# A change to a kernel

A Trainium2 kernel in raw Bass. Each change is traced through the code before it is run; then its result is given, and at the end why.

## The inputs

From the reference program:

~~~python
D_MODEL = 1024
BATCH = 1
SEQ = 1024
DEPTH = 1
CHUNK = 64
D_MIX = D_MODEL
M_HEADS = 4
M_WIDTH = D_MIX // 2
M_HEAD_DIM = M_WIDTH // M_HEADS
CONV_K = 4
A_HEADS = 4
A_WIDTH = D_MIX - M_WIDTH
A_VDIM = A_WIDTH // A_HEADS
A_QKDIM = A_VDIM // 2
D_IN = 4 * M_WIDTH + 2 * M_HEADS + 3 * A_WIDTH
N_BUCKETS = 32
MAX_DISTANCE = 128
Q_BLOCK = 128
N_EXPERTS = 32
TOP_K = 4
D_FF = D_MODEL
SWIGLU_LIMIT = 7.0
SWIGLU_ALPHA = 1.702
EXPERT_BLOCK = 128
EPS = 1e-5
kernel_name = "hybrid_mlstm_diffattn_moe_block"
_drawn_inputs = setup_inputs
def setup_inputs(seed: int = 0) -> dict:
    key = jax.random.key(seed)
    ks = jax.random.split(key, 24)
    f32 = jnp.float32
    nrm = lambda k, s, sc: jax.random.normal(k, s, f32) * sc
    gate_b = jnp.concatenate([
        nrm(ks[5], (DEPTH, M_HEADS), 0.1),
        3.0 + 3.0 * jax.random.uniform(ks[6], (DEPTH, M_HEADS), f32)], axis=-1)
    return {
        "x": jax.random.normal(ks[0], (BATCH, SEQ, D_MODEL), f32),
        "rel_bias": nrm(ks[1], (N_BUCKETS, A_HEADS), 0.5),
        "norm1_g": 1.0 + nrm(ks[2], (DEPTH, D_MODEL), 0.02),
        "w_in": nrm(ks[3], (DEPTH, D_MODEL, D_IN), D_MODEL ** -0.5),
        "conv_w": nrm(ks[4], (DEPTH, CONV_K, 2 * M_WIDTH), CONV_K ** -0.5),
        "conv_b": nrm(ks[7], (DEPTH, 2 * M_WIDTH), 0.01),
        "gate_b": gate_b,
        "mlstm_norm_g": 1.0 + nrm(ks[8], (DEPTH, M_WIDTH), 0.02),
        "lam_q1": nrm(ks[9], (DEPTH, A_QKDIM), 0.1),
        "lam_k1": nrm(ks[10], (DEPTH, A_QKDIM), 0.1),
        "lam_q2": nrm(ks[11], (DEPTH, A_QKDIM), 0.1),
        "lam_k2": nrm(ks[12], (DEPTH, A_QKDIM), 0.1),
        "diff_norm_g": 1.0 + nrm(ks[13], (DEPTH, A_VDIM), 0.02),
        "w_out": nrm(ks[14], (DEPTH, D_MIX, D_MODEL), D_MIX ** -0.5),
        "norm2_g": 1.0 + nrm(ks[15], (DEPTH, D_MODEL), 0.02),
        "router_w": nrm(ks[16], (DEPTH, D_MODEL, N_EXPERTS), D_MODEL ** -0.5),
        "router_b": nrm(ks[17], (DEPTH, N_EXPERTS), 0.01),
        "w_gu": nrm(ks[18], (DEPTH, N_EXPERTS, D_MODEL, 2 * D_FF), D_MODEL ** -0.5),
        "b_gu": nrm(ks[19], (DEPTH, N_EXPERTS, 2 * D_FF), 0.01),
        "w_down": nrm(ks[20], (DEPTH, N_EXPERTS, D_FF, D_MODEL), D_FF ** -0.5),
        "b_down": nrm(ks[21], (DEPTH, N_EXPERTS, D_MODEL), 0.01),
        "final_g": 1.0 + nrm(ks[22], (D_MODEL,), 0.02),
    }
def setup_inputs(seed=0):
    import zlib
    import numpy as np
    out = dict(_drawn_inputs(seed))
    spreads = {}
    factors = {'conv_b': 3.311, 'lam_k1': 4.294, 'b_gu': 8.0, 'b_down': 8.0, 'final_g': 2.824}
    for name, (base, spread) in spreads.items():
        noise = np.random.default_rng([zlib.crc32(name.encode()), seed]).standard_normal(out[name].shape)
        drawn = base * np.exp(spread * noise) if base else spread * noise
        out[name] = __import__('jax').numpy.asarray(drawn.astype(out[name].dtype))
    for name, factor in factors.items():
        out[name] = (out[name] * factor).astype(out[name].dtype)
    return out
~~~

## The kernel

This version passes the check below. Parts that the changes do not touch are left out, as marked.

~~~python
from contextlib import ExitStack
import numpy as np
import concourse.bass as bass
from concourse import mybir
F32 = mybir.dt.float32
F32R = mybir.dt.float32r
I32 = mybir.dt.int32
U32 = mybir.dt.uint32
ACT = mybir.ActivationFunctionType
ALU = mybir.AluOpType
X = mybir.AxisListType.X
P = 128
SEQ = 1024
D_MODEL = 1024
NT = SEQ // P
KT = D_MODEL // P
HEADS = 4
HD = 128
QKD = 64
CONV_K = 4
N_BUCKETS = 32
MAX_DISTANCE = 128
CHUNK = 64
N_REL = 3 * P - 1
# ... lines 25 to 28 left out
N_EXPERTS = 32
TOP_K = 4
D_FF = 1024
LIMIT = 7.0
ALPHA = 1.702
HEAD_CHAIN = 200
ds = bass.ds
class Steps:
    def __init__(self, sem, per=1, credit=0):
        self.sem, self.per, self.credit = sem, per, credit
    def at(self, turn, k):
        return turn * self.per + (self.credit + k)
class Chain:
    def __init__(self, per=0):
        self.per, self.base, self.n = per, 0, 0
    def turn(self, i):
        self.base, self.n = i * self.per, 0
    def next(self):
        self.n += 1
        return self.base + self.n
# ... lines 49 to 80 left out
    at, n = {}, 0
    for k, v in c.items():
        at[k] = (n, n + v.shape[1])
# ... lines 84 to 90 left out
def setup(nc, k):
# ... lines 92 to 115 left out
    with ExitStack() as c:
        table = c.enter_context(nc.sbuf_tensor("table", [N_BUCKETS, HEADS], F32))
        tabs = c.enter_context(nc.sbuf_tensor("tabs", [N_BUCKETS, HEADS, P], F32))
        rows = c.enter_context(nc.sbuf_tensor("rows", [P, HEADS, N_REL], F32))
# ... lines 120 to 154 left out
        def _(dve):
# ... lines 156 to 174 left out
            dve.tensor_copy(k.far[:, :], rows[:, :, 0]).then_inc(setup_chain, 1)
# ... lines 176 to 180 left out
            for h in range(HEADS):
                dve.tensor_tensor(k.near[:, h, P:], k.near[:, h, P:], k.c["chunk"], ALU.add).then_inc(setup_chain, 1)
                dve.wait_ge(setup_chain, step.next())
def norm_and_turn(nc, k):
    S = k.steps
    HALF = NT // 2
    x_loaded = [S(f"tile_loaded{t}", 16) for t in range(NT)]
# ... lines 188 to 195 stand in the diff
    low = S("u_low", NT)
    with ExitStack() as c:
        sb = lambda n, s, d=F32: c.enter_context(nc.sbuf_tensor(n, s, d))
        xt = sb("xt", [P, NT, D_MODEL])
# ... lines 200 to 212 left out
        def _(act):
            def root_means(g):
# ... lines 215 to 222 left out
                nc.scalar.activation(ms[:, at], ssq[:, at], ACT.Sqrt, scale=1.0 / D_MODEL,
                                     bias=k.eps[:, 0:1]).then_inc(mean_eps.sem, 1)
# ... lines 225 to 230 left out
        def _(dve):
            def scale(g):
# ... lines 233 to 266 left out
def token_projections(nc, k):
    S = k.steps
    GROUPS = 3
    HALF = HEADS * HD // 2
# ... lines 271 to 273 left out
    made = S("tok_made", 2 * NT, credit=1)
# ... lines 275 to 288 left out
    with ExitStack() as c:
        sb = lambda n, s, d=F32: c.enter_context(nc.sbuf_tensor(n, s, d))
        raw = [sb(f"wt_raw{p}", [P, KT, HALF]) for p in range(2)]
        wh = [sb(f"wt_h{p}", [P, KT, HALF], F32R) for p in range(2)]
        wl = [sb(f"wt_l{p}", [P, KT, HALF], F32R) for p in range(2)]
# ... lines 294 to 305 left out
        acc = [c.enter_context(nc.psum_tensor(f"acc{n}", [P, HEADS, HD], F32)) for n in range(4)]
# ... lines 307 to 465 left out
def heads(nc, k):
    S = k.steps
# ... lines 468 to 494 left out
    mean_eps = S("head_mean", 2)
    rstd_ready = S("head_rstd", 2)
# ... lines 497 to 504 left out
    ASCALE = float(QKD) ** -0.5
    with ExitStack() as c:
        sb = lambda n, s, d=F32: c.enter_context(nc.sbuf_tensor(n, s, d))
        raw = [sb(f"wc_raw{p}", [P, KT, P]) for p in range(2)]
        wh = [sb(f"wc_h{p}", [P, KT, P], F32R) for p in range(2)]
        wl = [sb(f"wc_l{p}", [P, KT, P], F32R) for p in range(2)]
# ... lines 511 to 536 left out
        big = [c.enter_context(nc.psum_tensor(f"big{p}", [P, SEQ], F32)) for p in range(2)]
# ... lines 538 to 625 left out
                    pe.transpose(k_ps, kT[:, at], k.c["ident"]).then_inc(sk.sem, 1)
# ... lines 627 to 734 left out
        def _(dve):
# ... lines 736 to 740 left out
            with dve.Fori(0, HEADS) as h:
# ... lines 742 to 747 left out
                def conv(j):
# ... lines 749 to 755 left out
                    for n in range(1, CONV_K):
                        ins = dve.scalar_tensor_tensor(out=cy[:, :], in0=src[:, n:n + SEQ], scalar=w(n),
# ... lines 758 to 771 left out
                for t in range(NT):
                    ins = dve.scalar_tensor_tensor(out=ee[:, t, :], in0=big[0][:, t * P:(t + 1) * P],
# ... lines 774 to 875 left out
class Kit:
    def __init__(self, nc, ctx, d, const_at):
        self.nc, self.ctx, self.d, self.const_at = nc, ctx, d, const_at
        self.passed = self.sem("waits_passed")
    def sb(self, name, shape, dt=F32):
        return self.ctx.enter_context(self.nc.sbuf_tensor(name, shape, dt))
    def sem(self, name):
        return self.ctx.enter_context(self.nc.semaphore(name))
    def steps(self, name, per=1, credit=0):
        return Steps(self.sem(name), per, credit)
def front(nc, k):
# ... lines 887 to 889 left out
    with ExitStack() as c:
        sb = lambda n, s, d=F32: c.enter_context(nc.sbuf_tensor(n, s, d))
# ... lines 892 to 899 left out
        norm_and_turn(nc, k)
        k.tok = sb("tok", [P, NT, 3, HEADS, VW])
# ... lines 902 to 915 stand in the diff
    w_loaded = [S(f"wo_loaded{n}", 16) for n in range(KT // 2)]
    small_loaded = S("route_tables_loaded", 16)
# ... lines 918 to 924 stand in the diff
    m_high = S("mix_high", 2, credit=2)
    m_low = S("mix_low", 2, credit=2)
    o_made = S("out_made", 2, credit=2)
    h_ready = S("h_ready", 2, credit=2)
    squares = S("h_squares", 2)
    root = S("h_root", 2)
    rstd_ready = S("h_rstd", 2, credit=2)
# ... lines 932 to 948 left out
    items = k.sem("items_chain")
# ... lines 950 to 952 left out
    with ExitStack() as c:
        sb = lambda n, s, d=F32: c.enter_context(nc.sbuf_tensor(n, s, d))
# ... lines 955 to 958 left out
        wh = sb("wo_h", [P, KT, D_MODEL], F32R)
        wl = sb("wo_l", [P, KT, D_MODEL], F32R)
# ... lines 961 to 963 left out
        blank = sb("blank", [P, 4 * P], I32)
# ... lines 965 to 982 left out
        mask = sb("mask", [P, N_EXPERTS])
        macc = sb("macc", [P, N_EXPERTS])
        base = sb("base", [P, 1, N_EXPERTS])
        sf = sb("sf", [P, TOP_K])
# ... lines 987 to 993 stand in the diff
        t_ps = ps("t_ps", [P, KT, P])
        l_ps = ps("l_ps", [P, 512])
        r_ps = ps("r_ps", [P, 512])
        block = c.enter_context(nc.Block())
        E = N_EXPERTS
        def is_last(i):
            return isinstance(i, int) and i == LAST
        def first(i, p):
# ... lines 1002 to 1008 left out
        def _(sp):
# ... lines 1010 to 1014 left out
            def load_x(i, p):
                sp.dma_start(ht[p][:, :], x_tiles[ds(2 * i + p, 1)].rearrange("o p d -> (o p) d")).then_inc(x_loaded[p].sem, 16)
# ... lines 1017 to 1025 left out
            sp.dma_start(rb[:, :], k.d["router_b"].partition_broadcast(P)).then_inc(small_loaded.sem, 16)
            for q in range(2):
                for n in range(3):
# ... lines 1029 to 1036 stand in the diff
                for p in two:
                    if not is_last(i):
# ... lines 1039 to 1042 left out
                    sp.dma_start(k.h_dram[at, :], ht[p][:, :]).then_inc(stored[p].sem, 16)
                    sp.dma_start(k.u2_dram[at, :], ut[p][:, :]).then_inc(stored[p].sem, 16)
# ... lines 1045 to 1061 left out
        def _(act):
# ... lines 1063 to 1068 left out
            def mean_square(i, p):
# ... lines 1070 to 1076 left out
                nc.scalar.activation(sm[p][:, 1:2], sm[p][:, 0:1], ACT.Sqrt, scale=1.0 / D_MODEL,
                                     bias=k.eps[:, 0:1]).then_inc(root.sem, 1)
# ... lines 1079 to 1154 left out
        def _(dve):
# ... lines 1156 to 1189 left out
            def pair(i):
                step.turn(i)
                for p in two:
# ... lines 1193 to 1209 left out
                    for n in range(TOP_K):
                        ins = dve.tensor_scalar(oh[:, n, :], k.c["expert"], f8[:, n:n + 1], None, ALU.is_equal)
# ... lines 1212 to 1221 left out
                    for n in range(TOP_K):
                        dve.tensor_scalar(pair_of[p][:, n, 1:2].bitcast(F32), e4[:, n:n + 1], es[:, 1:2], None, ALU.mult)
                        ins = dve.tensor_copy(pair_of[p][:, n, 0:1], tokf[:, :])
# ... lines 1225 to 1229 left out
            for n in range(KT):
                dve.wait_ge(w_high.sem, w_high.at(n, 1))
                dve.tensor_tensor(wl[:, n, :], raw(n), wh[:, n, :], ALU.subtract).then_inc(w_low.sem, 1)
# ... lines 1233 to 1239 left out
            made = Chain()
            dve.memset(it[:, :], 1.0).then_inc(items, 1)
            dve.wait_ge(items, made.next())
# ... lines 1243 to 1253 stand in the diff
            dve.tensor_copy(iv[:, 3 * ITEMS:], it[:, 4:5]).then_inc(items, 1)
            dve.wait_ge(items, made.next())
            dve.wait_ge(item_mm, 2)
            dve.tensor_copy(it[:, 6:7], r_ps[0:E, 0:1]).then_inc(items, 1)
            dve.wait_ge(items, made.next())
            dve.tensor_tensor(it[:, 7:8], it[:, 6:7], it[:, 4:5], ALU.subtract).then_inc(items, 1)
            dve.wait_ge(items, made.next())
            index = k.c["index"][0:E, :]
            a, b, r = iw[:, 0:ITEMS], iw[:, ITEMS:2 * ITEMS], iw[:, 2 * ITEMS:]
            v = [iv[:, n * ITEMS:(n + 1) * ITEMS] for n in range(3)]
            dve.tensor_scalar(a, index, it[:, 7:8], None, ALU.is_ge).then_inc(items, 1)
            dve.wait_ge(items, made.next())
            dve.tensor_scalar(b, index, it[:, 6:7], None, ALU.is_lt).then_inc(items, 1)
# ... lines 1267 to 1273 stand in the diff
            dve.tensor_scalar(it[:, 5:6], k.c["self"][0:E, :], float(SEQ), None, ALU.mult).then_inc(items, 1)
            dve.wait_ge(items, made.next())
            dve.tensor_scalar(b, r, it[:, 5:6], None, ALU.add).then_inc(items, 1)
            dve.wait_ge(items, made.next())
            dve.tensor_tensor(v[1], b, a, ALU.mult).then_inc(items, 1)
# ... lines 1279 to 1287 stand in the diff
            dve.tensor_copy(k.items[:, :], l_ps[0:1, 0:3 * ITEMS + 1]).then_inc(items, 1)
            dve.wait_ge(items, made.next())
# ... lines 1290 to 1295 stand in the diff
                if n:
                    pool.wait_ge(b_parts.sem, b_parts.at(0, n))
                pool.tensor_copy(k.bias[hi, n * 1024:(n + 1) * 1024], b_raw[n][hi, :])
                pool.tensor_copy(b_hi[lo, :], b_raw[n][lo, :]).then_inc(b_high.sem, 1)
                pool.wait_ge(b_high.sem, b_high.at(0, n + 1))
# ... lines 1301 to 1307 stand in the diff
                    pool.sem_inc(k.passed, 1)
                    for n in range(TOP_K):
                        pool.indirect_dma_start(
                            out=k.slot_table, out_offset=bass.IndirectOffsetOnAxis(ap=si[p][:, n:n + 1].bitcast(U32), axis=0),
                            in_=pair_of[p][:, n, :], in_offset=None).then_inc(scattered[p].sem, 16)
                    pool.wait_ge(scattered[p].sem, scattered[p].at(i, 64))
                    pool.sem_inc(pairs_sent.sem, 1)
# ... lines 1315 to 1342 stand in the diff
        ps = lambda n, s: c.enter_context(nc.psum_tensor(n, s, F32))
        bias, raw = k.bias, k.raw
# ... lines 1345 to 1367 stand in the diff
            steps = l_split_pool if on_pool else l_split
            before = sum((c in POOL_CHUNKS) == on_pool for c in range(own + 1))
            return steps.sem, steps.at(i, turns * steps.per + before)
        @block.sync
        def _(sp):
            def chunk(i, e, ch):
                sp.wait_ge(*low_done(i, ch - RAW))
                sp.dma_start(raw[ch % RAW][:, :, :], k.d["w_experts"][ds(e, 1), ch % CH].rearrange("o p k n -> (o p) k n")
                             ).then_inc(raw_loaded[ch % RAW].sem, 16)
            items = count(sp)
            with sp.Fori(0, items) as i:
# ... lines 1379 to 1381 left out
                e = sp.value_load(k.items[0:1, ds(i + 1, 1)], min_val=0, max_val=N_EXPERTS - 1)
                for ch in range(CH, CH + RAW):
                    chunk(i, e, ch)
            for s in range(RAW):
# ... lines 1386 to 1404 stand in the diff
                               ALU.subtract).then_inc(l_split_pool.sem, 1)
# ... lines 1406 to 1443 stand in the diff
                with eng.If(both > 0):
                    body(i, 2)
                with eng.Else():
                    body(i, 1)
# ... lines 1448 to 1459 stand in the diff
                for b in range(blocks):
                    for n in range(2):
                        last = pe.transpose(a_ps[:, b, n, :], av[g % 2][:, b, n * P:(n + 1) * P], k.c["ident"])
                last.then_inc(act_turned.sem, 1)
            def products(i, ch, blocks):
                g, half = GROUP_OF[ch], HALF_OF[ch]
                if half == 0:
                    if g < 2:
                        pe.wait_ge(y_read.sem, y_read.at(i, g - 1))
# ... lines 1469 to 1485 stand in the diff
                pe.wait_ge(sel_ready.sem, sel_ready.at(i, 1))
                for ch in range(8):
                    products(i, ch, blocks)
                    if ch >= 3 and ch % 2 == 1:
# ... lines 1490 to 1493 left out
                products(i, 9, blocks)
                turn_act(i, 3, blocks)
                turn_x(i, 1)
                pe.wait_ge(a_low.sem, a_low.at(i, 4))
# ... lines 1498 to 1509 stand in the diff
            def high(i, ch):
                act.wait_ge(raw_loaded[ch % RAW].sem, raw_loaded[ch % RAW].at(i, 16 * (ch // RAW + 1)))
# ... lines 1512 to 1520 stand in the diff
                nc.scalar.activation(sg[:, 0:blocks, :], tg[:, 0:blocks, :], ACT.Sigmoid,
                                     scale=ALPHA).then_inc(sig_ready.sem, 1)
            def high_act(i, g, blocks):
# ... lines 1524 to 1544 stand in the diff
                        high_act(i, g, blocks)
                high_x(i, 0)
                high_act(i, 3, blocks)
                high_x(i, 1)
                high(i, CH)
                high(i, CH + 1)
# ... lines 1551 to 1597 stand in the diff
                    low(i, 2 * g + 4)
                    swiglu(i, g, blocks)
                    low(i, 2 * g + 5)
                    if g < 3:
                        low_act(i, g, blocks)
                low_x(i, 0)
                low_act(i, 3, blocks)
# ... lines 1605 to 1623 stand in the diff
        sb = lambda n, s, d=F32: c.enter_context(nc.sbuf_tensor(n, s, d))
        fg = sb("fg", [P, D_MODEL])
        ht = sb("h_all", [P, NT, D_MODEL])
        ot = sb("out_all", [P, NT, D_MODEL])
# ... lines 1628 to 1630 left out
        block = c.enter_context(nc.Block())
        @block.sync
        def _(sp):
            for t in range(NT):
# ... lines 1635 to 1641 stand in the diff
        def _(act):
            for g in range(2):
                for t in range(g * HALF, (g + 1) * HALF):
                    act.wait_ge(h_loaded[t].sem, h_loaded[t].at(1, 16))
                    nc.scalar.activation(ot[:, t, :], ht[:, t, :], ACT.Square, accum_out=ssq[:, t:t + 1]).then_inc(squares.sem, 1)
                act.wait_ge(squares.sem, squares.at(1, (g + 1) * HALF))
                at = slice(g * HALF, (g + 1) * HALF)
                nc.scalar.activation(rms[:, at], ssq[:, at], ACT.Sqrt, scale=1.0 / D_MODEL,
                                     bias=k.eps[:, 0:1]).then_inc(root.sem, 1)
        @block.vector
        def _(dve):
            dve.wait_ge(g_loaded.sem, g_loaded.at(0, 16))
            for g in range(2):
                at = slice(g * HALF, (g + 1) * HALF)
                dve.wait_ge(root.sem, root.at(1, g + 1))
                dve.reciprocal(rstd[:, at], rms[:, at]).then_inc(rstd_ready.sem, 1)
                dve.wait_ge(rstd_ready.sem, rstd_ready.at(1, g + 1))
                for t in range(g * HALF, (g + 1) * HALF):
# ... lines 1660 to 1672 stand in the diff
    final_norm(nc, k, out)
def lay_out(inputs):
# ... lines 1675 to 1688 left out
    half = lambda w: w.reshape(N_EXPERTS, 2, KT // 2, P, -1).transpose(1, 0, 3, 2, 4)
# ... lines 1690 to 1729 left out
~~~

## The check

Each version is built for the chip and then run in the instruction-level simulator with its race detector on. The run must end, and the outputs must be finite and agree with the reference within bounds. A version can fail by a data race, a semaphore race, a deadlock, NaN or inf, wrong values, a read of memory that it has not written, or a refusal by the build. The simulator fills memory that was never written with NaN and refuses most reads of bytes that still belong to an earlier tile.

## Change 1, to the kernel above

~~~diff
--- before.py
+++ after.py
@@ -188,8 +188,8 @@
     squares = S("squares", NT)
     mean_eps = S("mean_eps", 2)
     rstd_ready = S("rstd_ready", 2)
-    k.norm_steps = x_loaded, squares, mean_eps, rstd_ready
     scaled = S("x_scaled", NT)
+    k.norm_steps = x_loaded, squares, mean_eps, rstd_ready, scaled
     x_turned = S("x_turned", NT)
     weighted = S("u_weighted", NT)
     high = S("u_high", NT)
@@ -902,14 +902,16 @@
         token_projections(nc, k)
         heads(nc, k)
 ITEMS = 64
-ROUND = 2 * P
+HALF_ROWS = P // 2
+SPARE = 2 * P
+MOST = SEQ // P
 CH = 12
 RAW = 6
 PARTS = 4
 GROUP_OF = (0, 0, 1, 1, 2, 2, 3, 3, 4, 5, 4, 5)
 LAST_CHUNK = (1, 3, 5, 7, 10, 11)
 HALF_OF = (0, 1, 0, 1, 0, 1, 0, 1, 0, 0, 1, 1)
-POOL_CHUNKS = (11,)
+POOL_CHUNKS = (5, 11)
 def mix_and_route(nc, k):
     S = k.steps
     x_tiles = k.d["x"].rearrange("(t p) d -> t p d", p=P)
@@ -918,7 +920,7 @@
     w_high = S("wo_high", 1)
     w_low = S("wo_low", 1)
     blanks = S("blanks_made", 1)
-    blank_stored = S("blanks_stored", 16)
+    blank_stored = S("blanks_stored", 32)
     rows_stored = S("unused_rows_zeroed", 16)
     loaded = [S(f"mix_loaded{p}", 16) for p in range(2)]
     x_loaded = [S(f"residual_loaded{p}", 16) for p in range(2)]
@@ -987,7 +989,7 @@
         si = [sb(f"si{p}", [P, TOP_K], I32) for p in two]
         tokf = sb("tokf", [P, 1])
         pair_of = [sb(f"pair{p}", [P, TOP_K, 2], I32) for p in two]
-        it = sb("it", [N_EXPERTS, 8])
+        it = sb("it", [N_EXPERTS, 16])
         iv = sb("iv", [N_EXPERTS, 3 * ITEMS + 1])
         iw = sb("iw", [N_EXPERTS, 3 * ITEMS])
         o_ps = [ps(f"o_ps{p}", [P, D_MODEL]) for p in two]
@@ -1029,8 +1031,9 @@
                     sp.dma_start(b_raw[n][q * N_EXPERTS:(q + 1) * N_EXPERTS, :],
                                  k.d["b_experts"].rearrange("e g n -> e (g n)")[:, n * 1024:(n + 1) * 1024]).then_inc(b_loaded.sem, 16)
             sp.wait_ge(blanks.sem, blanks.at(0, 2))
-            sp.dma_start(k.slot_table.rearrange("(p n) o -> p (n o)", p=P), blank[:, :]).then_inc(blank_stored.sem, 16)
-            for n in range(ROUND // P):
+            sp.dma_start(k.slot_table[0:N_EXPERTS * SEQ].rearrange("(p n) o -> p (n o)", p=P), blank[:, :]).then_inc(blank_stored.sem, 16)
+            sp.dma_start(k.slot_table[N_EXPERTS * SEQ:].rearrange("(p n) o -> p (n o)", p=16), blank[0:16, 0:8]).then_inc(blank_stored.sem, 16)
+            for n in range(SPARE // P):
                 for rows in (k.h_dram, k.u2_dram):
                     sp.dma_start(rows[SEQ + n * P:SEQ + (n + 1) * P, :], zrow[:, :]).then_inc(rows_stored.sem, 16)
             def pair(i):
@@ -1243,11 +1246,11 @@
             dve.wait_ge(item_mm, 1)
             dve.tensor_copy(it[:, 0:1], l_ps[0:E, 0:1]).then_inc(items, 1)
             dve.wait_ge(items, made.next())
-            for n in range(1, 4):
-                ins = dve.tensor_scalar(it[:, n:n + 1], it[:, 0:1], float(ROUND * n), None, ALU.is_gt)
+            for n in range(1, MOST):
+                ins = dve.tensor_scalar(it[:, 7 + n:8 + n], it[:, 0:1], float(P * n + HALF_ROWS), None, ALU.is_gt)
             ins.then_inc(items, 1)
             dve.wait_ge(items, made.next())
-            dve.tensor_reduce(it[:, 5:6], it[:, 1:4], X, ALU.add).then_inc(items, 1)
+            dve.tensor_reduce(it[:, 5:6], it[:, 8:7 + MOST], X, ALU.add).then_inc(items, 1)
             dve.wait_ge(items, made.next())
             dve.tensor_scalar(it[:, 4:5], it[:, 5:6], 1.0, None, ALU.add).then_inc(items, 1)
             dve.wait_ge(items, made.next())
@@ -1267,7 +1270,7 @@
             dve.wait_ge(items, made.next())
             dve.tensor_tensor(a, a, b, ALU.mult).then_inc(items, 1)
             dve.wait_ge(items, made.next())
-            dve.tensor_scalar(r, index, it[:, 7:8], float(ROUND), ALU.subtract, ALU.mult).then_inc(items, 1)
+            dve.tensor_scalar(r, index, it[:, 7:8], float(P), ALU.subtract, ALU.mult).then_inc(items, 1)
             dve.wait_ge(items, made.next())
             dve.tensor_scalar(v[0], a, k.c["self"][0:E, :], None, ALU.mult).then_inc(items, 1)
             dve.wait_ge(items, made.next())
@@ -1279,9 +1282,11 @@
             dve.wait_ge(items, made.next())
             dve.tensor_scalar(b, r, -1.0, it[:, 0:1], ALU.mult, ALU.add).then_inc(items, 1)
             dve.wait_ge(items, made.next())
-            dve.tensor_scalar(b, b, float(P), None, ALU.is_gt).then_inc(items, 1)
-            dve.wait_ge(items, made.next())
-            dve.tensor_tensor(v[2], b, a, ALU.mult).then_inc(items, 1)
+            dve.scalar_tensor_tensor(out=a, in0=b, scalar=float(P + HALF_ROWS), in1=a,
+                                     op0=ALU.is_le, op1=ALU.mult).then_inc(items, 1)
+            dve.wait_ge(items, made.next())
+            dve.scalar_tensor_tensor(out=v[2], in0=b, scalar=float(P), in1=a,
+                                     op0=ALU.is_gt, op1=ALU.mult).then_inc(items, 1)
             dve.wait_ge(items, made.next())
             assert made.n == ITEM_STEPS
             dve.wait_ge(item_mm, 3)
@@ -1290,6 +1295,7 @@
         @block.gpsimd
         def _(pool):
             pool.sem_inc(pairs_sent.sem, pairs_sent.credit)
+            pool.memset(k.bias[2 * N_EXPERTS:, :].bitcast(F32), 0.0)
             pool.wait_ge(b_loaded.sem, b_loaded.at(0, 96))
             hi, lo = slice(0, N_EXPERTS), slice(N_EXPERTS, 2 * N_EXPERTS)
             for n in range(3):
@@ -1301,7 +1307,7 @@
                 pool.tensor_tensor(k.bias[lo, n * 1024:(n + 1) * 1024], b_raw[n][lo, :], b_hi[lo, :],
                                    ALU.subtract).then_inc(b_parts.sem, 1)
             pool.wait_ge(b_parts.sem, b_parts.at(0, 3))
-            pool.wait_ge(blank_stored.sem, blank_stored.at(0, 16))
+            pool.wait_ge(blank_stored.sem, blank_stored.at(0, 32))
             with pool.Fori(0, NT // 2) as i:
                 for p in two:
                     pool.wait_ge(slot_ready.sem, slot_ready.at(i, p + 1))
@@ -1315,28 +1321,31 @@
 ITEM_STEPS = 19
 def experts(nc, k):
     S = k.steps
+    H = HALF_ROWS
     raw_loaded = k.raw_loaded
     h_split = S("w_high_split", CH)
     l_split = S("w_low_split", CH - len(POOL_CHUNKS), credit=5)
     l_split_pool = S("w_low_split_pool", len(POOL_CHUNKS), credit=4)
     parts_used = S("parts_used", CH, credit=1)
-    idx_loaded = S("idx_loaded", 16)
+    idx_loaded = S("idx_loaded", 48)
     xg_loaded = S("xg_loaded", 32)
+    pairs_kept = S("next_pairs_kept", 1, credit=2)
     x_turned = S("xg_turned", 2)
     x_high = S("xg_high", 2)
     x_low = S("xg_low", 2)
     sel_ready = S("expert_picked", 1)
     gu_read = S("gate_up_read", 4)
+    folded = S("second_high_copied", 6)
     y_read = S("y_read", 2, credit=2)
     gate_ready = S("gate_clamped", 4)
     sig_ready = S("sigmoid_ready", 4)
-    prod = S("up_times_gate", 4)
+    prod = S("up_times_gate", 8)
     act_ready = S("act_ready", 4, credit=1)
     act_turned = S("act_turned", 4, credit=2)
     a_high = S("act_high", 4)
     a_low = S("act_low", 4, credit=1)
-    y_stored = S("y_stored", 32)
-    rows_added = S("rows_added", 1, credit=1)
+    y_stored = S("y_stored", 32, credit=32)
+    rows_added = S("rows_added", 1)
     mine_ready = S("mine_ready", 1)
     with ExitStack() as c:
         sb = lambda n, s, d=F32: c.enter_context(nc.sbuf_tensor(n, s, d))
@@ -1345,23 +1354,27 @@
         wh = [sb(f"wh{s}", [P, 4, 512], F32R) for s in range(PARTS)]
         wl = [sb(f"wl{s}", [P, 4, 512], F32R) for s in range(PARTS)]
         table = sb("pairs", [P, 2, 2], I32)
-        mine = [sb(f"mine{b}", [P, 2], I32) for b in range(2)]
+        ahead = sb("pairs_next", [P, 2, 2], I32)
+        mine = sb("pairs_mine", [P, 2, 2], I32)
         xg = [sb(f"xg{b}", [P, D_MODEL]) for b in range(2)]
-        xh = [sb(f"xh{b}", [P, KT, P], F32R) for b in range(2)]
-        xl = [sb(f"xl{b}", [P, KT, P], F32R) for b in range(2)]
-        sel = sb("sel", [2 * N_EXPERTS, P], F32R)
+        xh, xl = sb("xh", [P, KT, P], F32R), sb("xl", [P, KT, P], F32R)
+        ah, al = sb("ah", [P, KT, P], F32R), sb("al", [P, KT, P], F32R)
+        xb = sb("xb", [P, KT, P], F32R)
+        ab = sb("ab", [P, KT, P], F32R)
+        sel = sb("sel", [P, 2, P], F32R)
         tg = sb("tg", [P, 2, 256])
         sg = sb("sg", [P, 2, 256])
         uc = sb("uc", [P, 2, 256])
+        hh = sb("hh", [H, 512])
+        fold = sb("fold", [H, 512])
         av = [sb(f"av{s}", [P, 2, 256]) for s in range(2)]
-        ah = [sb(f"ah{b}", [P, KT, P], F32R) for b in range(2)]
-        al = [sb(f"al{b}", [P, KT, P], F32R) for b in range(2)]
         y = sb("y", [P, 2, D_MODEL])
         acc = [[ps(f"acc{s}{b}", [P, 512]) for b in range(2)] for s in range(2)]
         x_ps = ps("x_ps", [P, KT, P])
         a_ps = ps("a_ps", [P, 2, 2, P])
         block = c.enter_context(nc.Block())
         count = lambda eng: eng.value_load(k.items[0:1, 3 * ITEMS:3 * ITEMS + 1], min_val=1, max_val=ITEMS - 2)
+        gate = lambda rows, b: mine[rows, b, 1:2].bitcast(F32)
         def low_done(i, ch):
             turns, own = divmod(ch, CH)
             on_pool = own in POOL_CHUNKS
@@ -1386,19 +1399,19 @@
                 sp.wait_ge(raw_loaded[s].sem, raw_loaded[s].at(items, 16))
             sp.sem_inc(k.passed, 1)
         def fetch(pool, n):
-            slot = pool.value_load(k.items[0:1, ds(n + ITEMS, 1)], min_val=0, max_val=N_EXPERTS * SEQ - ROUND)
-            pool.dma_start(table[:, :, :], k.slot_table[ds(slot, ROUND), :].rearrange("(b p) o -> p b o", p=P)
-                           ).then_inc(idx_loaded.sem, 16)
-            pool.wait_ge(idx_loaded.sem, idx_loaded.at(n, 16))
-            pool.sem_inc(k.passed, 1)
-            for b in range(2):
+            slot = pool.value_load(k.items[0:1, ds(n + ITEMS, 1)], min_val=0, max_val=N_EXPERTS * SEQ - P)
+            pool.dma_start(table[:, 0, :], k.slot_table[ds(slot, P), :]).then_inc(idx_loaded.sem, 16)
+            for q in range(2):
+                pool.dma_start(table[q * H:(q + 1) * H, 1, :], k.slot_table[ds(slot + P, H), :]).then_inc(idx_loaded.sem, 16)
+        def gather(pool):
+            for b, rows in ((0, slice(0, P)), (1, slice(0, H))):
                 pool.indirect_dma_start(
-                    out=xg[b][:, :], out_offset=None, in_=k.u2_dram,
-                    in_offset=bass.IndirectOffsetOnAxis(ap=table[:, b, 0:1].bitcast(U32), axis=0)).then_inc(xg_loaded.sem, 16)
+                    out=xg[b][rows, :], out_offset=None, in_=k.u2_dram,
+                    in_offset=bass.IndirectOffsetOnAxis(ap=table[rows, b, 0:1].bitcast(U32), axis=0)).then_inc(xg_loaded.sem, 16)
         def pick(pool, n):
             e = pool.value_load(k.items[0:1, ds(n, 1)], min_val=0, max_val=N_EXPERTS - 1)
-            pool.tensor_copy(sel[:, :], k.c["pick"][0:2 * N_EXPERTS, ds(e, 1)].broadcast_to([2 * N_EXPERTS, P])
-                             ).then_inc(sel_ready.sem, 1)
+            pool.tensor_copy(sel[:, 0, :], k.c["pick"][:, ds(e, 1)].broadcast_to([P, P]))
+            pool.tensor_copy(sel[:, 1, 0:H], k.c["pick"][:, ds(e, 1)].broadcast_to([P, H])).then_inc(sel_ready.sem, 1)
         def pool_low(pool, i, ch):
             pool.wait_ge(h_split.sem, h_split.at(i, ch + 1))
             pool.tensor_tensor(wl[ch % PARTS][:, :, :], raw[ch % RAW][:, :, :], wh[ch % PARTS][:, :, :],
@@ -1406,38 +1419,54 @@
         @block.gpsimd
         def _(pool):
             pool.sem_inc(l_split_pool.sem, l_split_pool.credit)
-            pool.sem_inc(rows_added.sem, rows_added.credit)
+            pool.sem_inc(y_stored.sem, y_stored.credit)
             fetch(pool, 0)
+            pool.memset(sel[:, 1, H:].bitcast(F32), 0.0).then_inc(pairs_kept.sem, 1)
+            pool.wait_ge(idx_loaded.sem, idx_loaded.at(0, 48))
+            pool.sem_inc(k.passed, 1)
+            gather(pool)
             pick(pool, 0)
+            pool.wait_ge(xg_loaded.sem, xg_loaded.at(0, 32))
+            pool.tensor_copy(ahead[:, :, :], table[:, :, :]).then_inc(pairs_kept.sem, 1)
+            pool.wait_ge(pairs_kept.sem, pairs_kept.at(0, 1))
+            pool.sem_inc(k.passed, 1)
+            fetch(pool, 1)
             with pool.Fori(0, count(pool)) as i:
-                for b in range(2):
-                    last = pool.tensor_copy(mine[b][:, :], table[:, b, :])
-                last.then_inc(mine_ready.sem, 1)
+                pool.wait_ge(x_turned.sem, x_turned.at(i, 2))
+                pool.wait_ge(idx_loaded.sem, idx_loaded.at(i, 96))
+                pool.sem_inc(k.passed, 1)
+                gather(pool)
+                pool_low(pool, i, 5)
+                pool.wait_ge(y_stored.sem, y_stored.at(i, 0))
+                pool.sem_inc(rows_added.sem, 1)
+                pool.wait_ge(pairs_kept.sem, pairs_kept.at(i, 1))
+                pool.tensor_copy(mine[:, :, :], ahead[:, :, :]).then_inc(mine_ready.sem, 1)
                 pool.wait_ge(mine_ready.sem, mine_ready.at(i, 1))
-                pool.wait_ge(x_turned.sem, x_turned.at(i, 2))
-                pool.wait_ge(xg_loaded.sem, xg_loaded.at(i, 32))
+                pool.wait_ge(xg_loaded.sem, xg_loaded.at(i, 64))
+                pool.tensor_copy(ahead[:, :, :], table[:, :, :]).then_inc(pairs_kept.sem, 1)
+                pool.wait_ge(pairs_kept.sem, pairs_kept.at(i, 2))
                 pool.sem_inc(k.passed, 1)
-                fetch(pool, i + 1)
-                for ch in POOL_CHUNKS:
-                    pool_low(pool, i, ch)
+                fetch(pool, i + 2)
+                pool_low(pool, i, 11)
                 pool.wait_ge(parts_used.sem, parts_used.at(i, 10))
                 pick(pool, i + 1)
                 both = pool.value_load(k.items[0:1, ds(i + 2 * ITEMS, 1)], min_val=0, max_val=1)
                 pool.wait_ge(y_read.sem, y_read.at(i, 2))
                 pool.sem_inc(k.passed, 1)
-                def add(b, n):
+                def add(b, rows, n):
                     pool.indirect_dma_start(
-                        out=k.h_dram, out_offset=bass.IndirectOffsetOnAxis(ap=mine[b][:, 0:1].bitcast(U32), axis=0),
-                        in_=y[:, b, :], in_offset=None, compute_op=ALU.add).then_inc(y_stored.sem, n)
+                        out=k.h_dram, out_offset=bass.IndirectOffsetOnAxis(ap=mine[rows, b, 0:1].bitcast(U32), axis=0),
+                        in_=y[rows, b, :], in_offset=None, compute_op=ALU.add).then_inc(y_stored.sem, n)
                 with pool.If(both > 0):
-                    add(0, 16)
-                    add(1, 16)
+                    add(0, slice(0, P), 16)
+                    add(1, slice(0, H), 16)
                 with pool.Else():
-                    add(0, 32)
-                pool.wait_ge(y_stored.sem, y_stored.at(i, 32))
-                pool.sem_inc(rows_added.sem, 1)
+                    add(0, slice(0, P), 32)
             items = count(pool)
             pool.wait_ge(xg_loaded.sem, xg_loaded.at(items, 32))
+            pool.wait_ge(idx_loaded.sem, idx_loaded.at(items, 96))
+            pool.wait_ge(y_stored.sem, y_stored.at(items, 0))
+            pool.sem_inc(k.passed, 1)
         def per_item(eng, body):
             with eng.Fori(0, count(eng)) as i:
                 both = eng.value_load(k.items[0:1, ds(i + 2 * ITEMS, 1)], min_val=0, max_val=1)
@@ -1448,12 +1477,14 @@
         @block.tensor
         def _(pe):
             pe.sem_inc(parts_used.sem, parts_used.credit)
+            def turn(b):
+                for n in range(KT):
+                    last = pe.transpose(x_ps[:, n, :], xg[b][:, n * P:(n + 1) * P], k.c["ident"])
+                last.then_inc(x_turned.sem, 1)
             def turn_x(i, b):
                 pe.wait_ge(xg_loaded.sem, xg_loaded.at(i, 64))
                 pe.wait_ge(x_low.sem, x_low.at(i, 2 + b))
-                for n in range(KT):
-                    last = pe.transpose(x_ps[:, n, :], xg[b][:, n * P:(n + 1) * P], k.c["ident"])
-                last.then_inc(x_turned.sem, 1)
+                turn(b)
             def turn_act(i, g, blocks):
                 pe.wait_ge(act_ready.sem, act_ready.at(i, g + 1))
                 pe.wait_ge(a_low.sem, a_low.at(i, g))
@@ -1469,17 +1500,20 @@
                     else:
                         pe.wait_ge(gu_read.sem, gu_read.at(i, g - 1))
                     for b in range(blocks):
-                        pe.matmul(acc[g % 2][b][:, :], sel[:, :], bias[:, g * 512:(g + 1) * 512], start=True, stop=False)
+                        pe.matmul(acc[g % 2][b][:, :], sel[:, b, :], bias[:, g * 512:(g + 1) * 512], start=True, stop=False)
                 pe.wait_ge(*low_done(i, ch))
                 s = ch % PARTS
-                hi, lo = (xh, xl) if g < 4 else (ah, al)
+                hi, lo, both = (xh, xl, xb) if g < 4 else (ah, al, ab)
                 for kk in range(4):
                     n = half * 4 + kk
-                    for b in range(blocks):
-                        out, end = acc[g % 2][b][:, :], half == 1 and kk == 3
-                        pe.matmul(out, lo[b][:, n, :], wh[s][:, kk, :], start=False, stop=False)
-                        pe.matmul(out, hi[b][:, n, :], wl[s][:, kk, :], start=False, stop=False)
-                        last = pe.matmul(out, hi[b][:, n, :], wh[s][:, kk, :], start=False, stop=end)
+                    end = half == 1 and kk == 3
+                    out = acc[g % 2][0][:, :]
+                    pe.matmul(out, lo[:, n, :], wh[s][:, kk, :], start=False, stop=False)
+                    pe.matmul(out, hi[:, n, :], wl[s][:, kk, :], start=False, stop=False)
+                    last = pe.matmul(out, hi[:, n, :], wh[s][:, kk, :], start=False, stop=end)
+                    if blocks == 2:
+                        pe.matmul(acc[g % 2][1][0:H, :], both[:, n, H:], wl[s][:, kk, :], start=False, stop=False)
+                        last = pe.matmul(acc[g % 2][1][:, :], both[:, n, :], wh[s][:, kk, :], start=False, stop=end)
                 last.then_inc(parts_used.sem, 1)
             def item(i, blocks):
                 pe.wait_ge(x_low.sem, x_low.at(i, 2))
@@ -1498,12 +1532,11 @@
                 products(i, 10, blocks)
                 products(i, 11, blocks)
             pe.sem_inc(act_turned.sem, act_turned.credit)
+            pe.wait_ge(pairs_kept.sem, pairs_kept.at(0, 0))
             for b in range(2):
                 pe.wait_ge(xg_loaded.sem, xg_loaded.at(0, 32))
                 pe.wait_ge(x_low.sem, x_low.at(0, b))
-                for n in range(KT):
-                    last = pe.transpose(x_ps[:, n, :], xg[b][:, n * P:(n + 1) * P], k.c["ident"])
-                last.then_inc(x_turned.sem, 1)
+                turn(b)
             per_item(pe, item)
         @block.scalar
         def _(act):
@@ -1512,9 +1545,20 @@
                 if ch >= PARTS - 1:
                     act.wait_ge(parts_used.sem, parts_used.at(i, ch - PARTS + 1))
                 nc.scalar.activation(wh[ch % PARTS][:, :, :], raw[ch % RAW][:, :, :], ACT.Copy).then_inc(h_split.sem, 1)
+            def copy_x(b):
+                if b == 0:
+                    return nc.scalar.activation(xh[:, :, :], x_ps[:, :, :], ACT.Copy)
+                return nc.scalar.activation(xb[:, :, H:], x_ps[:, :, 0:H], ACT.Copy)
             def high_x(i, b):
                 act.wait_ge(x_turned.sem, x_turned.at(i, 2 + b + 1))
-                nc.scalar.activation(xh[b][:, :, :], x_ps[:, :, :], ACT.Copy).then_inc(x_high.sem, 1)
+                copy_x(b).then_inc(x_high.sem, 1)
+            def fold_high(i, g):
+                act.wait_ge(parts_used.sem, parts_used.at(i, LAST_CHUNK[g] + 1))
+                if g == 0:
+                    act.wait_ge(y_read.sem, y_read.at(i, 0))
+                else:
+                    act.wait_ge(gu_read.sem, gu_read.at(i, g))
+                nc.scalar.activation(hh[:, :], acc[g % 2][1][H:, :], ACT.Copy).then_inc(folded.sem, 1)
             def sigmoid(i, g, blocks):
                 act.wait_ge(gate_ready.sem, gate_ready.at(i, g + 1))
                 act.wait_ge(act_ready.sem, act_ready.at(i, g))
@@ -1524,21 +1568,31 @@
                 act.wait_ge(act_turned.sem, act_turned.at(i, g + 1))
                 if g == 0:
                     act.wait_ge(parts_used.sem, parts_used.at(i, 0))
-                for b in range(blocks):
-                    last = nc.scalar.activation(ah[b][:, 2 * g:2 * g + 2, :], a_ps[:, b, :, :], ACT.Copy)
+                last = nc.scalar.activation(ah[:, 2 * g:2 * g + 2, :], a_ps[:, 0, :, :], ACT.Copy)
+                if blocks == 2:
+                    last = nc.scalar.activation(ab[:, 2 * g:2 * g + 2, H:], a_ps[:, 1, :, 0:H], ACT.Copy)
                 last.then_inc(a_high.sem, 1)
             def out(i, half, blocks):
                 act.wait_ge(parts_used.sem, parts_used.at(i, LAST_CHUNK[4 + half] + 1))
-                act.wait_ge(rows_added.sem, rows_added.at(i, 0))
+                act.wait_ge(rows_added.sem, rows_added.at(i, 1))
                 act.wait_ge(mine_ready.sem, mine_ready.at(i, 1))
-                for b in range(blocks):
-                    last = nc.scalar.activation(y[:, b, half * 512:half * 512 + 512], acc[half][b][:, :], ACT.Copy,
-                                                scale=mine[b][:, 1:2].bitcast(F32))
-                last.then_inc(y_read.sem, 1)
+                first = nc.scalar.activation(y[:, 0, half * 512:half * 512 + 512], acc[half][0][:, :], ACT.Copy,
+                                             scale=gate(slice(0, P), 0))
+                if blocks == 1:
+                    first.then_inc(y_read.sem, 1)
+                else:
+                    if half == 0:
+                        act.wait_ge(gu_read.sem, gu_read.at(i, 4))
+                    else:
+                        act.wait_ge(y_read.sem, y_read.at(i, 1))
+                    nc.scalar.activation(hh[:, :], acc[half][1][H:, :], ACT.Copy,
+                                         scale=gate(slice(H, P), 1)).then_inc(folded.sem, 1)
             def item(i, blocks):
                 high(i, 3)
                 for g in range(4):
                     high(i, 2 * g + 4)
+                    if blocks == 2:
+                        fold_high(i, g)
                     sigmoid(i, g, blocks)
                     high(i, 2 * g + 5)
                     if g < 3:
@@ -1551,47 +1605,74 @@
                 out(i, 0, blocks)
                 high(i, CH + 2)
                 out(i, 1, blocks)
+                if blocks == 1:
+                    act.wait_ge(y_read.sem, y_read.at(i, 2))
+                    act.sem_inc(folded.sem, folded.per)
+            nc.scalar.preload_act_table(ACT.Sigmoid)
             act.sem_inc(y_read.sem, y_read.credit)
             for ch in range(PARTS - 1):
                 high(0, ch)
             for b in range(2):
                 act.wait_ge(x_turned.sem, x_turned.at(0, b + 1))
-                nc.scalar.activation(xh[b][:, :, :], x_ps[:, :, :], ACT.Copy).then_inc(x_high.sem, 1)
+                copy_x(b).then_inc(x_high.sem, 1)
             per_item(act, item)
         @block.vector
         def _(dve):
             dve.sem_inc(act_ready.sem, act_ready.credit)
             dve.sem_inc(a_low.sem, a_low.credit)
+            dve.memset(xg[1][H:, :], 0.0).then_inc(pairs_kept.sem, 1)
+            dve.memset(tg[H:, 1, :], 0.0)
+            dve.memset(uc[H:, 1, :], 0.0)
             def low(i, ch):
                 if ch % CH in POOL_CHUNKS:
                     return
                 dve.wait_ge(h_split.sem, h_split.at(i, ch + 1))
                 dve.tensor_tensor(wl[ch % PARTS][:, :, :], raw[ch % RAW][:, :, :], wh[ch % PARTS][:, :, :],
                                   ALU.subtract).then_inc(l_split.sem, 1)
+            def rest_x(b):
+                if b == 0:
+                    return dve.tensor_tensor(xl[:, :, :], x_ps[:, :, :], xh[:, :, :], ALU.subtract)
+                return dve.tensor_tensor(xb[:, :, 0:H], x_ps[:, :, 0:H], xb[:, :, H:], ALU.subtract)
             def low_x(i, b):
                 dve.wait_ge(x_high.sem, x_high.at(i, 2 + b + 1))
-                dve.tensor_tensor(xl[b][:, :, :], x_ps[:, :, :], xh[b][:, :, :], ALU.subtract).then_inc(x_low.sem, 1)
+                rest_x(b).then_inc(x_low.sem, 1)
             def swiglu(i, g, blocks):
                 dve.wait_ge(parts_used.sem, parts_used.at(i, LAST_CHUNK[g] + 1))
-                for b in range(blocks):
-                    last = dve.tensor_scalar(tg[:, b, :], acc[g % 2][b][:, 0:256], LIMIT, None, ALU.min)
-                last.then_inc(gate_ready.sem, 1)
-                for b in range(blocks):
-                    last = dve.tensor_scalar(uc[:, b, :], acc[g % 2][b][:, 256:512], LIMIT, -LIMIT, ALU.min, ALU.max)
-                last.then_inc(gu_read.sem, 1)
-                dve.wait_ge(gu_read.sem, gu_read.at(i, g + 1))
+                first, second = acc[g % 2]
+                gate_1 = dve.tensor_scalar(tg[:, 0, :], first[:, 0:256], LIMIT, None, ALU.min)
+                if blocks == 1:
+                    gate_1.then_inc(gate_ready.sem, 1)
+                up_1 = dve.tensor_scalar(uc[:, 0, :], first[:, 256:512], LIMIT, -LIMIT, ALU.min, ALU.max)
+                if blocks == 1:
+                    up_1.then_inc(gu_read.sem, 1)
+                    dve.wait_ge(gu_read.sem, gu_read.at(i, g + 1))
+                    dve.sem_inc(prod.sem, 1)
+                else:
+                    dve.wait_ge(folded.sem, folded.at(i, g + 1))
+                    dve.tensor_tensor(fold[:, :], second[0:H, :], hh[:, :], ALU.add).then_inc(gu_read.sem, 1)
+                    dve.wait_ge(gu_read.sem, gu_read.at(i, g + 1))
+                    dve.tensor_scalar(tg[0:H, 1, :], fold[:, 0:256], LIMIT, None, ALU.min).then_inc(gate_ready.sem, 1)
+                    dve.tensor_scalar(uc[0:H, 1, :], fold[:, 256:512], LIMIT, -LIMIT, ALU.min, ALU.max).then_inc(prod.sem, 1)
+                    dve.wait_ge(prod.sem, prod.at(i, 2 * g + 1))
+                    dve.wait_ge(gate_ready.sem, gate_ready.at(i, g + 1))
                 a, b_, s = uc[:, 0:blocks, :], tg[:, 0:blocks, :], sg[:, 0:blocks, :]
                 dve.scalar_tensor_tensor(out=a, in0=a, scalar=1.0, in1=b_, op0=ALU.add, op1=ALU.mult).then_inc(prod.sem, 1)
-                dve.wait_ge(prod.sem, prod.at(i, g + 1))
+                dve.wait_ge(prod.sem, prod.at(i, 2 * g + 2))
                 dve.wait_ge(sig_ready.sem, sig_ready.at(i, g + 1))
                 dve.wait_ge(act_turned.sem, act_turned.at(i, g - 1))
                 dve.tensor_tensor(av[g % 2][:, 0:blocks, :], a, s, ALU.mult).then_inc(act_ready.sem, 1)
             def low_act(i, g, blocks):
                 dve.wait_ge(a_high.sem, a_high.at(i, g + 1))
-                for b in range(blocks):
-                    last = dve.tensor_tensor(al[b][:, 2 * g:2 * g + 2, :], a_ps[:, b, :, :],
-                                             ah[b][:, 2 * g:2 * g + 2, :], ALU.subtract)
+                at = slice(2 * g, 2 * g + 2)
+                last = dve.tensor_tensor(al[:, at, :], a_ps[:, 0, :, :], ah[:, at, :], ALU.subtract)
+                if blocks == 2:
+                    last = dve.tensor_tensor(ab[:, at, 0:H], a_ps[:, 1, :, 0:H], ab[:, at, H:], ALU.subtract)
                 last.then_inc(a_low.sem, 1)
+            def out_second(i, half):
+                dve.wait_ge(folded.sem, folded.at(i, 5 + half))
+                dve.scalar_tensor_tensor(out=y[0:H, 1, half * 512:half * 512 + 512], in0=acc[half][1][0:H, :],
+                                         scalar=gate(slice(0, H), 1), in1=hh[:, :],
+                                         op0=ALU.mult, op1=ALU.add).then_inc(y_read.sem, 1)
             def item(i, blocks):
                 low(i, 3)
                 for g in range(4):
@@ -1605,19 +1686,22 @@
                 low_x(i, 1)
                 low(i, CH)
                 low(i, CH + 1)
+                if blocks == 2:
+                    out_second(i, 0)
                 low(i, CH + 2)
+                if blocks == 2:
+                    out_second(i, 1)
             dve.sem_inc(l_split.sem, l_split.credit)
             for ch in range(PARTS - 1):
                 low(0, ch)
             for b in range(2):
                 dve.wait_ge(x_high.sem, x_high.at(0, b + 1))
-                dve.tensor_tensor(xl[b][:, :, :], x_ps[:, :, :], xh[b][:, :, :], ALU.subtract).then_inc(x_low.sem, 1)
+                rest_x(b).then_inc(x_low.sem, 1)
             per_item(dve, item)
 def final_norm(nc, k, out):
     S = k.steps
     HALF = NT // 2
-    h_loaded, squares, root, rstd_ready = k.norm_steps
-    normed = S("normed", NT)
+    h_loaded, squares, root, rstd_ready, normed = k.norm_steps
     stored = S("out_stored", 16)
     g_loaded = S("fg_loaded", 16)
     with ExitStack() as c:
@@ -1635,7 +1719,7 @@
                 sp.dma_start(ht[:, t, :], k.h_dram[t * P:(t + 1) * P, :]).then_inc(h_loaded[t].sem, 16)
             sp.dma_start(fg[:, :], k.d["final_g"].partition_broadcast(P)).then_inc(g_loaded.sem, 16)
             for t in range(NT):
-                sp.wait_ge(normed.sem, normed.at(0, t + 1))
+                sp.wait_ge(normed.sem, normed.at(1, t + 1))
                 sp.dma_start(out[t * P:(t + 1) * P, :], ot[:, t, :]).then_inc(stored.sem, 16)
             sp.wait_ge(stored.sem, stored.at(0, 16 * NT))
         @block.scalar
@@ -1660,13 +1744,13 @@
                     dve.scalar_tensor_tensor(out=ot[:, t, :], in0=ht[:, t, :], scalar=rstd[:, t:t + 1], in1=fg[:, :],
                                              op0=ALU.mult, op1=ALU.mult).then_inc(normed.sem, 1)
 def back(nc, k, out):
-    k.h_dram = nc.dram_tensor("h_dram", (SEQ + ROUND, D_MODEL), F32, kind="Internal").ap()
-    k.u2_dram = nc.dram_tensor("u2_dram", (SEQ + ROUND, D_MODEL), F32, kind="Internal").ap()
-    k.slot_table = nc.dram_tensor("slot_table", (N_EXPERTS * SEQ, 2), I32, kind="Internal").ap()
+    k.h_dram = nc.dram_tensor("h_dram", (SEQ + SPARE, D_MODEL), F32, kind="Internal").ap()
+    k.u2_dram = nc.dram_tensor("u2_dram", (SEQ + SPARE, D_MODEL), F32, kind="Internal").ap()
+    k.slot_table = nc.dram_tensor("slot_table", (N_EXPERTS * SEQ + HALF_ROWS, 2), I32, kind="Internal").ap()
     k.items = k.sb("items", [1, 3 * ITEMS + 1], I32)
     with ExitStack() as c:
         k.raw = [c.enter_context(nc.sbuf_tensor(f"raw{s}", [P, 4, 512], F32)) for s in range(RAW)]
-        k.bias = c.enter_context(nc.sbuf_tensor("bias", [2 * N_EXPERTS, 6 * 512], F32R))
+        k.bias = c.enter_context(nc.sbuf_tensor("bias", [P, 6 * 512], F32R))
         k.raw_loaded = [k.steps(f"raw_loaded{s}", 16 * CH // RAW) for s in range(RAW)]
         mix_and_route(nc, k)
         experts(nc, k)
~~~

### Trace

1. Hunks in order.
- `k.norm_steps` also carries `scaled`.
- `ROUND` gives way to `HALF_ROWS` = 64, `SPARE` = 256 and `MOST` = 8; `POOL_CHUNKS` = (5, 11).
- `blank_stored` per 32; `it` is 16 wide; a second blank DMA fills the table's tail.
- Item arithmetic: seven thresholds, step P, new `v[2]`.
- `k.bias` has 128 rows, with rows 64 and up memset.
- `experts`: counts of `idx_loaded`, `y_stored`, `rows_added`, `prod`; new `pairs_kept`, `folded`; new `ahead`, `xb`, `ab`, `hh`, `fold`; single `xh`, `xl`, `ah`, `al`, `mine`.
- `fetch`, `gather`, `pick` and the Pool loop change; the second block has 64 rows, with low and high halves stacked in one stationary operand.
- ACT and DVE gain `fold_high`, `out_second` and zero fills; `normed` reuses `scaled`; the size of `slot_table` changes.

2. Item arithmetic. Thresholds 192, 320, ..., 960 land in columns 8 to 14 (`7+n`, n=1..7), and the reduce reads `8:15`. Count 192 gives one item with b=192, so `v[2]`=1. Count 193 gives two items: the first has b=193 and the `is_le` 192 clears it; the second has b=65 and gives 0. Count 1024 gives eight items, the last with 128 rows. `v[0]` and `v[1]` are made from `a` before `a` is overwritten. Three incremented steps replace three, so `ITEM_STEPS` = 19 holds.

3. Does the table read leave its bounds? The highest slot is 31*1024+896 = 32640 = N_EXPERTS*SEQ-P. Adding 128+64 gives 32832, the new table length. The tail is 64 rows of 2, seen as 16 by 8, matching `blank[0:16, 0:8]`. `fetch(i+2)` reaches n = items+1 <= 63, inside the second third of `k.items`. The blank contents are left out.

4. Pool counters. `fetch` adds 48. The prologue reaches 48, then 96; loop i waits 48i+96, and `fetch(i+2)` raises it to 48i+144. The tail wait of 48*items+96 is met. `xg_loaded` is 32 after the prologue and 32i+64 after the gather in trip i. `table` is overwritten only after the gather landed and `ahead` was copied. `y_stored` starts at 32: trip 0 waits 32, trip 1 waits 64, the tail waits 32*items+32. The Trainium skill asks for a DMA semaphore at 0 on first use; here the credit is a plain count and the arithmetic holds, but a small risk stays.

5. Chunk 5 on Pool. `l_split` has per 10. For i=0 the raw loads of chunks 6 to 10 ask for 5+1=6 up to 5+5=10, and the credit is 5. The next item's chunk 5 asks `l_split_pool` for 4+2=6, credit 4. Chunk 11 asks for `low_done(i, 5)` = 2i+5, Pool's first increment of the trip. Pool's write of `wl[1]` follows `h_split` 6, whose ACT wait needs chunks 0 and 1 used. No cycle: in this trip, before `h_split`, Pool waits for `x_turned.at(i,2)`, reached in item i-1 or the prologue, and for `idx_loaded.at(i,96)`, from its own DMAs.

6. `pairs_kept`, credit 2. Three prologue increments: the Pool memset of `sel`, the DVE memset of `xg[1][H:]`, the Pool copy into `ahead`. PE waits for 2. Can the two Pool increments meet it without DVE's? Pool's copy waits only for `xg_loaded` 32, so nothing printed orders it after the DVE memset. As a pure count, the wait is ambiguous. What does the ambiguity endanger? PE reads `xg[1]` only after `x_low.at(0, 1)` = 1, which DVE gives in `rest_x(0)`, queued behind its memset, and the skill calls the VectorE queue strict FIFO. `sel` is read after `sel_ready`, behind Pool's memset on each core. Pool's own wait for 3 needs all three. The data is ordered; a strict semaphore check could still object. In simulated time the DVE memset finishes well before two rounds of DMA.

7. The stacked product. The bias matmul uses `sel[:, 1, :]`, with columns 64 and up zero, and starts all 128 output rows. `both[:, n, :]` times `wh` puts low in rows 0:64 and high in 64:128; `both[:, n, H:]` times `wl` adds to rows 0:64. The halves sum to the three wanted terms. The extra contraction rows 64:128 meet zero bias rows. `pick` is now read on 128 partitions; its making is left out, though `k.c["index"][0:E, :]` slices suggest full-height constants.

8. `hh` and the accumulator banks. ACT reads `acc[g%2][1][H:]` after `parts_used`; DVE reads rows 0:H of that bank only after `folded.at(i, g+1)`. ACT's reuse of `hh` waits for `y_read.at(i,0)` at g=0, `gu_read.at(i,g)` for g=1..3, `gu_read.at(i,4)` for half 0 and `y_read.at(i,1)` for half 1. A two-block item gives `folded` 4+2=6; a one-block item adds `folded.per` = 6 after its own reads. PE's release by `gu_read` comes from the add, behind both reads of block 0 and after ACT's copy. `out_second` follows ACT's waits on `rows_added` and `mine_ready` through `folded`.

9. Deadlock at the item's end? ACT: out 0, high 14, out 1; out 1 needs DVE's `out_second(0)`. DVE: low 12, low 13, `out_second(0)`, low 14, and low 14 needs ACT's high 14, which precedes out 1. Acyclic.

10. `prod` per 8: two-block gives `uc` at 2g+1 and the product at 2g+2; one-block gives `sem_inc` then the product. Unused rows of `tg` and `uc` are memset to 0 and stay 0 under (0+1)*0, so `av` is finite.

11. Gates. `table[:, 1, :]` holds the same 64 pairs in both halves, so `gate(slice(H,P),1)` scales the high rows correctly and `gate(slice(0,H),1)` the low ones. Gather and scatter use only rows 0:H. `add` has one PSUM tensor input at most elsewhere: `fold` and `out_second` take one PSUM and one SBUF tensor starting at partition 0, legal.

12. Space: six 4 KiB x/a buffers replace eight; `hh` and `fold` add 4 KiB and `sel` 512 B. The sum shrinks. The PSUM buffers are unchanged.

13. `normed.at(1, t+1)` = 8+t+1 assumes eight `x_scaled` increments earlier; those lines are left out, but `per` = NT says so. `preload_act_table` is a builder call whose rules are not printed.

14. Weighing: no fault in values, bounds, space or order of data was found. The riskiest new access is PE's read of `xg[1][H:]`; it closes on `pe.wait_ge(x_low.sem, x_low.at(0, b))` at b=1. The remaining doubt is the mixed-engine `pairs_kept` wait, which would be reported as a semaphore race if anything is. The forecast is a pass, with that reservation.

Verdict before the run: it passes the check (chance of passing: 60 in 100).

### Result

The version failed with a semaphore race.

~~~text
SemaphoreRace: Pool (I-5218) increments semaphore 236:next_pairs_kept from 2 to 3 and is not ordered after PE (I-5418)'s wait for it >= 2, which can be met by DVE (I-6433) (incremented it to 1) and also by this update: on hardware the wait may pass after either.
~~~

## Trying a fix

Step 6 found it: PE's (I-5418) `pairs_kept.at(0, 0)` asks for 2, and Pool's copy (I-5218), raising the count from 2 to 3, can stand in for DVE's memset (I-6433). Repair needs every prologue increment counted: `pairs_kept.at(0, 1)`, which is 3.

~~~diff
--- before.py
+++ after.py
@@ -1533,5 +1533,5 @@
                 products(i, 11, blocks)
             pe.sem_inc(act_turned.sem, act_turned.credit)
-            pe.wait_ge(pairs_kept.sem, pairs_kept.at(0, 0))
+            pe.wait_ge(pairs_kept.sem, pairs_kept.at(0, 1))
             for b in range(2):
                 pe.wait_ge(xg_loaded.sem, xg_loaded.at(0, 32))
~~~

Only three increments come before the loop, so 3 needs both of Pool's and DVE's. Pool's next increment follows `x_turned.at(0, 2)`, which PE signals after this wait. No deadlock arises: Pool's copy needs only its DMAs, whose `xg_loaded` count PE awaits anyway. The main remaining risk is a second fault hidden behind this one, such as the credit on the DMA semaphore `y_stored` or a left-out line; a pass is likelier. Chance of passing: 84 in 100.

The patched version stopped with an error in the simulator.

~~~text
RuntimeError: Attempt to update semaphore #251 y_stored in software dma but it must start at 0 and instead its value is 32
~~~

### A second try, on top of the first

The first fault no longer shows: the run now stops at another one, which it hid. The message names `y_stored` (#251), found at 32 when a software DMA first updates it, where 0 is required. The change's `credit=32` brings this about: Pool's `pool.sem_inc(y_stored.sem, y_stored.credit)` adds 32 before the loop, and trip 0's `add` is the first DMA on that semaphore. Step 4 raised this rule but let it pass. The credit serves `y_stored.at(i, 0)`, which is 32i+32. A repair must start at 0 and still supply those 32, by DMAs. Two transfers of 16 into `mine` do so; trip 0 waits for both before it overwrites `mine`. Waiting at the trip's end would undo the deferred wait. No other printed DMA semaphore has a credit.

~~~diff
--- before.py
+++ after.py
@@ -1420,5 +1420,6 @@
         def _(pool):
             pool.sem_inc(l_split_pool.sem, l_split_pool.credit)
-            pool.sem_inc(y_stored.sem, y_stored.credit)
+            for b in range(2):
+                pool.dma_start(mine[:, b, :], k.slot_table[b * P:(b + 1) * P, :]).then_inc(y_stored.sem, 16)
             fetch(pool, 0)
             pool.memset(sel[:, 1, H:].bitcast(F32), 0.0).then_inc(pairs_kept.sem, 1)
~~~

The first updates now come from DMAs at 0 and sum to 32, so trip 0 waits for 32, trip 1 for 64, and the tail for 32*items+32. The transfers read `slot_table`, stored in the earlier block, and write disjoint halves of `mine`, which Pool overwrites only after the wait. No space is added. What remains is a further hidden fault in the loop, since the run stopped at the first `add`; a pass is still likelier. Chance of passing: 80 in 100.

The patched version passed the check.

The passing run confirms both patches together: PE's wait now counts all three prologue increments, and `y_stored` starts at 0. The patched version was not run on a chip. The second patch cures its fault and keeps the deferred wait; its two small transfers bring data that nothing uses. The first also makes PE's opening transposes wait for Pool's copy into `ahead`, which their data does not need. Two sentences of the tries are too strict. The first fault did not need every prologue increment counted: a wait that orders Pool's copy after DVE's increment would also meet the rule. The second did not need the 32 supplied: with no credit and no `sem_inc`, `y_stored.at(i, 0)` is 32i, trip 0 has no earlier `add` to wait for, and the tail waits for 32*items. A wait for 0 already stands in the kernel, as `x_low.at(0, b)` at b=0. The second of these repairs was not run.

## Why change 1 failed

An increment that a wait does not count is safe when it is ordered after the wait, or after the increments that the wait counts. Pool's copy, which makes the third increment, was ordered neither after PE's wait nor after DVE's increment. Before the change there was no such wait: the gathers filled `xg` whole and `pick` filled `sel` whole, so PE had no zero fill to wait for.

The second rule is the one in the second message: a semaphore that a software DMA (one issued from GpSimd) updates must be 0 at its first such use. Before the change `y_stored` had no credit, and the starting count stood on `rows_added`, which Pool raises by `sem_inc`.

On a chip the early pass would likely damage nothing. PE reads `xg[1]` only after `x_low.at(0, 1)` = 1, which DVE gives in `rest_x(0)`, several instructions behind its memset on a queue the skill's TensorE page calls strict FIFO. PE reads `sel` after `sel_ready`, which follows Pool's memset on the same cores. Not run.

The trace in hindsight. Step 6 saw the ambiguous wait, then closed on data order and on "In simulated time the DVE memset finishes well before two rounds of DMA". Both were the wrong test: the check lists a semaphore race apart from a data race, and the detector asks about order, not arrival time. Step 14 kept the doubt yet forecast a pass at 60.

Step 4 was right to flag the credit on `y_stored`, then weighed it as a small risk because "the arithmetic holds", and step 14 does not name it. The first try's run stopped on exactly that point: the starting value is a requirement of its own, whatever the sums give.

One smaller slip did not bear on the result. Step 2 says "Three incremented steps replace three", but the hunk that makes `v[2]` replaces two incremented steps with two; `ITEM_STEPS` = 19 holds all the same.

To carry over. When more than one engine or DMA adds to a semaphore, check for each wait that every increment it does not count is ordered after the wait or after the increments it counts; otherwise that increment may be able to stand in for a missing one. Data ordered by other semaphores does not clear that wait with the race detector. A semaphore that software DMAs (those issued from GpSimd) increment must also be 0 at its first such use, so a starting credit on it cannot come from `sem_inc`: leave the credit out of the waited counts, or let DMAs supply it.
